# A change to a kernel

A Trainium2 kernel in raw Bass. Each change is traced through the code before it is run; then its result is given, and at the end why.

## The inputs

From the reference program:

~~~python
D_MODEL = 1024
BATCH = 1
SEQ = 256
DEPTH = 2
N_MIXERS = 2
HEAD_DIM = 64
N_HEADS = D_MODEL // HEAD_DIM
N_RWKV = (DEPTH + 1) // 2
N_MOBA = DEPTH // 2
DECAY_LORA = max(32, int(round(1.8 * D_MODEL ** 0.5 / 32)) * 32)
AAA_LORA = max(32, int(round(1.8 * D_MODEL ** 0.5 / 32)) * 32)
GATE_LORA = max(32, int(round(0.6 * D_MODEL ** 0.8 / 32)) * 32)
GN_EPS = HEAD_DIM * 1e-5
MOBA_BLOCK = 256
MOBA_TOPK = 3
Q_CHUNK = 128
ROPE_THETA = 10000.0
D_FF = -(-8 * D_MODEL // (3 * 256)) * 256
ALPHA = (2 * DEPTH) ** 0.25
BETA = (8 * DEPTH) ** -0.25
LN_EPS = 1e-5
DEPTH_2 = 1
N_MEM = 256
CONV_CH = D_MODEL
CONV_WIDTH = 31
N_HEADS_2 = 8
HEAD_DIM_2 = D_MODEL // N_HEADS_2
ATTN_W = N_HEADS_2 * HEAD_DIM_2
IDX_HEADS = 8
IDX_DIM = 64
TOPK_MAX = 256
Q_BLOCK = 128
X_HEADS = 4
X_HEAD_DIM = 128
X_W = X_HEADS * X_HEAD_DIM
D_FF_2 = 4 * D_MODEL
EPS = 1e-6
IN_SIZES = (CONV_CH, CONV_CH, ATTN_W, ATTN_W, ATTN_W, IDX_HEADS * IDX_DIM, IDX_DIM, IDX_HEADS, D_MODEL, D_MODEL)
def setup_inputs(seed=0):
    out = dict(first_inputs(seed))
    for name, value in second_inputs(seed + 1).items():
        if name != "x":
            out[name + "_2"] = value
    return out
def setup_inputs(seed=0):
    import zlib
    import numpy as np
    out = dict(_drawn_inputs(seed))
    spreads = {}
    factors = {'rwkv_w1': 5.401,
     'rwkv_w2': 5.311,
     'rwkv_a0': 4.056,
     'rwkv_k_k': 5.147,
     'rwkv_k_a': 3.688,
     'rwkv_gn_g': 3.933,
     'rwkv_gn_b': 6.626,
     'norm_mix_g_2': 3.373,
     'b_gate_2': 8.0,
     'conv_b_2': 3.853,
     'conv_ln_g_2': 7.099,
     'conv_ln_b_2': 7.965,
     'norm_x_g_2': 8.0,
     'norm_mem_g_2': 8.0,
     'norm_ffn_g_2': 9.617,
     'norm_final_g_2': 8.093}
    for name, (base, spread) in spreads.items():
        noise = np.random.default_rng([zlib.crc32(name.encode()), seed]).standard_normal(out[name].shape)
        drawn = base * np.exp(spread * noise) if base else spread * noise
        out[name] = __import__('jax').numpy.asarray(drawn.astype(out[name].dtype))
    for name, factor in factors.items():
        out[name] = (out[name] * factor).astype(out[name].dtype)
    return out
~~~

## The kernel

This version passes the check below. Parts that the changes do not touch are left out, as marked.

~~~python
from contextlib import ExitStack
import numpy as np
import concourse.bass as bass
from concourse import mybir
F32 = mybir.dt.float32
F32R = mybir.dt.float32r
ALU = mybir.AluOpType
ACT = mybir.ActivationFunctionType
AX = mybir.AxisListType.X
C = 1024
T = 256
KT = 8
# ... lines 13 to 18 left out
EPS = 1e-6
NEG = -1e30
TAKEN = -3e38
VECS = ['mu0', 'mu1', 'mu2', 'mu3', 'mu4', 'mu5', 'w0h', 'a0h', 'k_k', 'k_a', 'r_k',
        'mixg0', 'mixb0', 'ffng0', 'ffnb0', 'mixg1', 'mixb1', 'ffng1', 'ffnb1',
        'conv_b', 'cln_g', 'cln_b', 'nmix', 'nx', 'nmem', 'nffn', 'bgc', 'bga'] + [f'cw{i}' for i in range(31)]
# ... lines 25 to 30 left out
NCST = _at
# ... lines 32 to 59 left out
class Queue:
    def __init__(self, sem):
        self.sem = sem
# ... lines 63 to 65 left out
    def wait(self, *toks):
        for t in toks:
            if t is None:
                continue
            if isinstance(t, list):
                self.wait(*t)
                continue
            s, v = t
            if self.seen.get(id(s), 0) < v:
                self.seen[id(s)] = v
                self.items.append(lambda e, s=s, v=v: e.wait_ge(s, v))
    def op(self, f, toks, sig=True):
        self.wait(*toks)
        if not sig:
            self.items.append(f)
            return None
        self.n += 1
        s = self.sem
        self.items.append(lambda e: f(e).then_inc(s, 1))
        return (s, self.n)
    @property
    def last(self):
        return (self.sem, self.n) if self.n else None
    def tt(self, out, a, b, op, *after):
        return self.op(lambda e: e.tensor_tensor(out, a, b, op), after)
    def ts(self, out, a, s1, s2, op0, op1, *after):
        if op1 is None:
            return self.op(lambda e: e.tensor_scalar(out, a, s1, None, op0), after)
        return self.op(lambda e: e.tensor_scalar(out, a, s1, s2, op0, op1), after)
    def stt(self, out, a, s, b, op0, op1, *after):
        return self.op(lambda e: e.scalar_tensor_tensor(out=out, in0=a, scalar=s, in1=b, op0=op0, op1=op1), after)
    def act(self, out, a, func, *after, scale=1.0, bias=0.0, accum=None):
        if accum is None:
            return self.op(lambda e: e.activation(out, a, func, bias=bias, scale=scale), after)
        return self.op(lambda e: e.activation(out, a, func, bias=bias, scale=scale, accum_out=accum), after)
    def mm(self, out, l, r, start, stop, *after, sig=False):
        return self.op(lambda e: e.matmul(out, l, r, start=start, stop=stop), after, sig)
    def tr(self, out, a, ident, *after, sig=False):
# ... lines 104 to 109 stand in the diff
    def dma(self, q, out, src, *after):
        q.wait(*after)
        self.v += 16
        s = self.sem
        q.items.append(lambda e: e.dma_start(out, src).then_inc(s, 16))
        return (s, self.v)
NRING = 3
# ... lines 117 to 122 stand in the diff
        CB = ctx.enter_context(nc.sbuf_tensor("CB", [128, NCST], F32))
        VB = ctx.enter_context(nc.sbuf_tensor("VB", [128, len(VECS) * 8], F32))
        RG = ctx.enter_context(nc.sbuf_tensor("RG", [128, NRING, 2048], F32))
        Hb = ctx.enter_context(nc.sbuf_tensor("Hb", [128, 2048], F32))
        Sb = ctx.enter_context(nc.sbuf_tensor("Sb", [128, 2048], F32))
        Xb = ctx.enter_context(nc.sbuf_tensor("Xb", [128, 2048], F32))
        KX = ctx.enter_context(nc.sbuf_tensor("KX", [128, 4, 256], F32))
        VX = ctx.enter_context(nc.sbuf_tensor("VX", [128, 2, 512], F32))
        ST = ctx.enter_context(nc.sbuf_tensor("ST", [128, 512], F32))
        HV = ctx.enter_context(nc.sbuf_tensor("HV", [128, 16], F32))
        with nc.sbuf_tensor("PA", [128, NPA], F32) as PA:
            pass
        AH = ctx.enter_context(nc.sbuf_tensor("AH", [128, 2048], F32R))
        AL = ctx.enter_context(nc.sbuf_tensor("AL", [128, 2048], F32R))
        WH = ctx.enter_context(nc.sbuf_tensor("WH", [128, NW, 2048], F32R))
        WL = ctx.enter_context(nc.sbuf_tensor("WL", [128, NW, 2048], F32R))
        with nc.sbuf_tensor("PF", [128, 2048], F32) as PF, nc.sbuf_tensor("HH", [128, 2, 512], F32R) as HH, \
                nc.sbuf_tensor("HL", [128, 2, 512], F32R) as HL:
            pass
        PH = ctx.enter_context(nc.sbuf_tensor("PH", [128, NPA - NLOW], F32))
        PS = [ctx.enter_context(nc.psum_tensor(f"PS{i}", [128, 512], F32)) for i in range(8)]
        def sem(n):
            return ctx.enter_context(nc.semaphore(n))
# ... lines 146 to 158 stand in the diff
            o, w = CST[n]
            return CB[:, o:o + w]
        def vec(n, k):
            i = VECS.index(n) * 8 + k
            return VB[:, i:i + 1]
        ident = cst('ident')
        bank_free = [None] * 8
        class Piece:
            pass
        def load(*parts, split=False, early=False):
            i = st.at
            st.at += 1
            if st.plan is None:
                st.spec.append((parts, split, early))
# ... lines 173 to 181 stand in the diff
                return
            p.used = list(toks)
# ... lines 184 to 189 stand in the diff
                return RG[:, n, :] if n < 3 else PA[:, NPA - (n - 2) * 2048:NPA - (n - 3) * 2048]
            return RG[:, i % 3, :]
# ... lines 192 to 198 stand in the diff
                    prev = st.owner[key]
                    if prev is None or prev.raw_free() is not None:
                        p = Piece()
                        p.i, p.split, p.used, p.done = n, split, None, None
                        p.raw_free = lambda p=p: p.done if p.split else p.used
                        p.ap = slot_of(n, early)
                        if prev is not None:
                            D.wait(prev.raw_free())
                        for dst, src in parts:
                            p.tok = st.sems[key].dma(D, dst(p.ap), src)
# ... lines 209 to 213 left out
                if n <= i + 2 and n < len(st.pieces):
# ... lines 215 to 218 left out
                    elif st.wowner[st.wn % NW] is None or st.wowner[st.wn % NW].used is not None:
# ... lines 220 to 228 left out
                        st.wn += 1
                        st.prep_n += 1
                        moved = True
                if not moved:
# ... lines 233 to 241 stand in the diff
        def rk(ready, k):
            return ready[k // 2] if isinstance(ready, PerK) else ready
        def mm3(out, l, r, start, stop, *after, sig=False):
            (lh, ll), (rh, rl) = l, r
            E.mm(out, lh, rh, start, False, *after)
            E.mm(out, lh, rl, False, False)
            return E.mm(out, ll, rh, False, stop, sig=sig)
# ... lines 249 to 252 left out
        def act_kt(k, tt):
            return hl(lambda a_: a_[:, k * 256 + tt * 128:k * 256 + tt * 128 + 128])
        def wsl(pc, n, k, c0, c1):
            return v3(pc.h, n)[:, k, c0:c1], v3(pc.l, n)[:, k, c0:c1]
        def wcols(W, c0, n, k0=0, kn=KT):
            src = W[k0 * 128:(k0 + kn) * 128, c0:c0 + n].rearrange("(k p) n -> p k n", p=128)
            return (lambda r: r[:, 0:kn * n].rearrange("p (k n) -> p k n", k=kn)), src
        def v3(ap, n):
            return ap.rearrange("p (a n) -> p a n", n=n)
        def fence():
            toks = [V.last, S.last, G.last, E.last]
            for q in (V, S, G, E):
                q.wait(*toks)
            return toks
        H = Hb[:, :].rearrange("p (t c) -> p t c", t=2)
        S1 = Sb[:, :].rearrange("p (t c) -> p t c", t=2)
        XT = Xb[:, :].rearrange("p (k t) -> p k t", k=8)
        def mode_b(W, c0, npair, evac, banks, ready, rhs=None, nk=KT):
            for j in range(npair):
                pc = load(wcols(W, c0 + 256 * j, 256), split=rhs is None, early=rhs is not None)
                b = banks[j % len(banks)]
                for m in range(2):
                    for k in range(nk):
                        o_ = PS[b][:, m * 256:(m + 1) * 256]
                        if rhs is None:
                            t = mm3(o_, wsl(pc, 256, k, m * 128, m * 128 + 128), act_k(k), k == 0, k == nk - 1,
                                    pc.tok, bank_free[b], rk(ready, k), sig=(m == 1 and k == nk - 1))
                        else:
                            t = E.mm(o_, v3(pc.ap, 256)[:, k, m * 128:(m + 1) * 128], rhs(k),
                                     k == 0, k == nk - 1, pc.tok, bank_free[b], rk(ready, k), sig=(m == 1 and k == nk - 1))
                free(pc, t)
                bank_free[b] = evac(j, PS[b][:, :].rearrange("p (m t) -> p m t", m=2), t)
        def mode_a(W, c0, nhalf, evac, banks, ready, lhs=None, nk=KT):
            for h in range(nhalf):
                bb = [banks[(2 * h + tt) % len(banks)] for tt in range(2)]
                for kp in range(nk // 4):
                    pc = load(wcols(W, c0 + 512 * h, 512, 4 * kp, 4), split=lhs is None, early=lhs is not None)
                    for tt in range(2):
                        for k in range(4):
# ... lines 292 to 295 left out
                            else:
                                t = E.mm(PS[bb[tt]][:, :], lhs(kk, tt), v3(pc.ap, 512)[:, k, :], *args, sig=(k == 3))
                        if kk == nk - 1:
                            bank_free[bb[tt]] = evac(h, tt, PS[bb[tt]][:, :], t)
# ... lines 300 to 313 stand in the diff
                    pv = PS[bk][:, m * 256:(m + 1) * 256]
                    if kp % 2 == 0 and g is not None:
                        e = S.act(dst[:, k, :], pv, ACT.Identity, t, scale=vec(g, k), bias=(vec(b, k) if b else 0.0))
                    elif g is not None:
# ... lines 318 to 327 left out
                if split:
                    sl = slice(kp * 512, kp * 512 + 512)
# ... lines 330 to 332 left out
                else:
                    toks.append(rel)
            return toks
        def rstd_of(var, o, eps, scale, ready):
            t = V.ts(o, var, scale, eps, ALU.mult, ALU.add, ready)
# ... lines 338 to 348 stand in the diff
                b = banks[2 * tt + h]
                e = V.stt(S1[:, tt, sl], H[:, tt, sl], ALPHA, PS[b][:, :], ALU.mult, ALU.add, toks[2 * tt + h], G.last, extra)
# ... lines 351 to 359 stand in the diff
                e = part(tt, 1)
                e = V.op(lambda q, o=ST[:, 8 + 2 * tt:10 + 2 * tt], i=ST[:, 16 + 12 * tt:28 + 12 * tt]: q.bn_aggr(o, i),
                         (V.last,))
                r = rstd_of(ST[:, 9 + 2 * tt:10 + 2 * tt], ST[:, 2 + tt:3 + tt], LN_EPS, 1.0, e)
                n.append(V.ts(S1[:, tt, :], S1[:, tt, :], ST[:, 8 + 2 * tt:9 + 2 * tt], ST[:, 2 + tt:3 + tt],
                              ALU.subtract, ALU.mult, r))
            pc = load((lambda r_: r_[:, 0:1024], gi.broadcast_to([128, 1024])),
                      (lambda r_: r_[:, 1024:2048], bi.broadcast_to([128, 1024])))
            x = to_chan(S1, XT, n, [0, 1, 2, 3], gname, bname)
            for tt in range(2):
                e = G.tt(H[:, tt, :], S1[:, tt, :], pc.ap[:, 0:1024], ALU.mult, n, pc.tok)
# ... lines 371 to 397 stand in the diff
                        e = V.op(lambda qq, o=s[:, 0:2], x=PS[b][:, :].rearrange("p (t s) -> p t s", t=2):
                                 qq.tensor_reduce(o, x, AX, ALU.max), (t, sm_free.get(i - 2)))
                        src = PS[b][:, :]
                    e = V.ts(s[:, 2:4], s[:, 0:2], -scale, None, ALU.mult, None, e)
                    for tt in range(2):
                        lo, hi = sp[tt]
                        x = S.act(P[:, i % 2, lo:hi], src[:, lo:hi], ACT.Exp, e, p_free.get(i - 2), scale=scale,
                                  bias=s[:, 2 + tt:3 + tt], accum=s[:, 4 + tt:5 + tt])
# ... lines 406 to 412 left out
                if 1 <= i <= nh:
# ... lines 414 to 426 left out
                    pt_t[h] = x
                if i >= 2:
                    h = i - 2
# ... lines 430 to 436 stand in the diff
                        t = E.mm(PS[b][parts, 0:256], v(h, 1), pt[:, 256:512], False, True, sig=True)
                    pt_free[h] = t
                    if last:
# ... lines 440 to 446 stand in the diff
            F = 256 * n
            hfree, gfree, ht = {}, {}, {}
            def down(j):
                pd = load(wcols(w_down, 0, 1024, 2 * j, 2), split=True)
# ... lines 451 to 487 left out
            return t
        def finish(src, ready):
# ... lines 490 to 501 stand in the diff
                r = area[:, o:o + n]
                o += n
# ... lines 504 to 507 left out
            VV = take(2048).rearrange("p (t c) -> p t c", t=2)
            YY = take(2048).rearrange("p (t c) -> p t c", t=2)
# ... lines 510 to 517 left out
            XX = take(2048).rearrange("p (k t) -> p k t", k=8)
# ... lines 519 to 521 left out
            TA = take(256)
            cs = take(516).rearrange("p (a t) -> p a t", t=129)
# ... lines 524 to 559 stand in the diff
            slot, t = mix(2, 5)
            wv = v3(pg.ap[:, 0:1280], 160)
# ... lines 562 to 568 stand in the diff
            bank_free[5] = bank_free[6] = low
            bank_free[7] = bank_free[3] = sgt
            vs, vt_ = mix(3, 3)
            vv_t = []
            def ev_v(h, tt, b, t):
                x = S.act(VV[:, tt, h * 512:h * 512 + 512], b, ACT.Copy, t)
                vv_t.append(x)
                return x
            mode_a(a['w_rkv'][2], 0, 2, ev_v, [0, 1, 2, 4], vt_, lhs=lambda k, tt: XM[vs][:, k, tt * 128:tt * 128 + 128])
# ... lines 578 to 583 stand in the diff
            bon_t, yps = [], []
# ... lines 585 to 595 left out
            for j in range(4):
# ... lines 597 to 603 left out
                toks = []
                for W, sl, b, rdy in ((W_K, ks, kb, kt_), (W_R, rs, rb, rt_)):
                    pc = load(wcols(W, 256 * j, 256), early=True)
                    wv = v3(pc.ap, 256)
# ... lines 608 to 614 stand in the diff
                if j == 3:
                    xm_free[ks], xm_free[rs] = tk, tr
                if j:
                    bonus(j - 1)
                for m in range(2):
                    k = 2 * j + m
                    sl = slice(m * 256, m * 256 + 256)
# ... lines 622 to 627 left out
                              e.tensor_tensor_scan(o_, cst('ones'), d1, 0.0, ALU.mult, ALU.add), (y, mset, prev))
# ... lines 629 to 641 left out
                for m in range(2):
                    k = 2 * j + m
                    sl = slice(m * 256, m * 256 + 256)
                    xk = S.act(kk[:, sl], PS[kb][:, sl], ACT.Copy, scale=vec('k_k', k))
# ... lines 646 to 651 stand in the diff
                y = V.op(lambda e: e.reciprocal(sg, sg), (y,))
                y = V.tt(kk, kk, sg, ALU.mult, y)
                x = S.act(rS, PS[rb][:, :], ACT.Copy, tr, prev, bon_t[-1] if bon_t else None)
# ... lines 655 to 664 left out
                for m in range(2):
                    k = 2 * j + m
                    sl = slice(m * 256, m * 256 + 256)
# ... lines 668 to 670 left out
                for m in range(2):
                    k = 2 * j + m
                    sl = slice(m * 256, m * 256 + 256)
# ... lines 674 to 679 stand in the diff
            AT = take(8192).rearrange("p (i s t) -> p i s t", i=16, s=4)
# ... lines 681 to 898 left out
            QQ = take(2048).rearrange("p (k t) -> p k t", k=8)
            KK = take(2048).rearrange("p (k t) -> p k t", k=8)
            VV = take(2048).rearrange("p (t c) -> p t c", t=2)
            OT = take(2048).rearrange("p (k t) -> p k t", k=8)
            raw = [take(512) for _ in range(2)]
            rc = [take(512) for _ in range(2)]
            TMP = take(3072)
# ... lines 906 to 945 stand in the diff
            t = ffn(a['ffn_w_in'][1], a['ffn_w_down'][1], 11, True, x1)
            residual_ln([4, 5, 6, 7], t, a['lnfg'][1:2, :], a['lnfb'][1:2, :], 'ffng1', 'ffnb1')
            if debug == 'layer1':
                return finish(H, G.last)
            fence()
            nrm = rms_norm(H, None)
            xt = to_chan(S1, XT, nrm, [0, 1, 2, 3], 'nmix')
            o = 0
            UB = take(8 * 286).rearrange("p (k t) -> p k t", k=8)
            CV = take(2048).rearrange("p (k t) -> p k t", k=8)
            QQ = take(2048).rearrange("p (k t) -> p k t", k=8)
            KK = take(2048).rearrange("p (k t) -> p k t", k=8)
# ... lines 958 to 964 stand in the diff
            sgb = [TMP[:, i * 512:(i + 1) * 512] for i in range(2)]
            QI = TMP[:, 1024:2048].rearrange("p (k t) -> p k t", k=4)
            KI = TMP[:, 2048:2304]
            RL = [TMP[:, 2304:2688], TMP[:, 2688:3072]]
# ... lines 969 to 975 stand in the diff
                def tap(i):
                    def f():
                        if i == 30:
                            tok[:] = [V.ts(CV[:, k, :], UB[:, k, 30:286], vec('cw30', k), vec('conv_b', k), ALU.mult, ALU.add, *tok)]
                        else:
                            tok[:] = [V.stt(CV[:, k, :], UB[:, k, i:i + 256], vec(f'cw{i}', k), CV[:, k, :],
                                            ALU.mult, ALU.add, *tok)]
                        conv_done[:] = tok
# ... lines 984 to 1015 left out
                def ev(j, b, t):
                    q_t.append(S.act(dst[:, 2 * j:2 * j + 2, :], b, ACT.Copy, t))
                    return q_t[-1]
# ... lines 1019 to 1057 left out
            y = V.tt(SC, SC, cst('cmask'), ALU.add, y)
            sel = [y]
# ... lines 1060 to 1065 stand in the diff
                lo, hi = sp[tt]
                m8 = ST[:, 200 + 8 * tt:208 + 8 * tt]
# ... lines 1068 to 1070 left out
            ops.append(later(lambda y: V.ts(SC, SC, TAKEN, None, ALU.is_equal, None, y)))
            ops.append(later(lambda y: V.tt(SC, SC, cst('c01'), ALU.mult, y)))
            ops.append(later(lambda y: V.ts(SC, SC, -1.0, -NEG, ALU.add, ALU.mult, y)))
# ... lines 1074 to 1079 stand in the diff
            mode_a(W, 4096, 2, ev_v3, [4, 5, 6, 7], xt)
            def ev_gate(dst, bname):
                def ev(j, b, t):
                    for m in range(2):
                        k = 2 * j + m
# ... lines 1085 to 1118 stand in the diff
                    d = dst[:, 2 * j:2 * j + 2, :]
# ... lines 1120 to 1129 stand in the diff
                hx.append(V.tt(hs, hs, b, ALU.add, t))
                return hx[-1]
            hx = []
            mode_a(a['w_mix_out'], 0, 2, add_h, [4, 6, 5, 7], sa_)
            if debug == 'mix2':
                return finish(H, hx)
            nrm = rms_norm(H, hx)
# ... lines 1137 to 1144 stand in the diff
            nrm = rms_norm(H, hx)
            x1 = to_chan(S1, XT, nrm, [0, 1, 2, 3], 'nffn')
# ... lines 1147 to 1152 left out
                    add_h(h, tt, PS[4 + 2 * tt + h][:, :], t[2 * tt + h])
            pc = load((lambda r: r[:, 0:1024], a['nfin'].broadcast_to([128, 1024])))
# ... lines 1155 to 1172 stand in the diff
        @block.vector
        def _(e):
# ... lines 1175 to 1177 left out
        def _(e):
# ... lines 1179 to 1181 left out
        def _(e):
# ... lines 1183 to 1234 left out
~~~

## The check

Each version is built for the chip and then run in the instruction-level simulator with its race detector on. The run must end, and the outputs must be finite and agree with the reference within bounds. A version can fail by a data race, a semaphore race, a deadlock, NaN or inf, wrong values, a read of memory that it has not written, or a refusal by the build. The simulator fills memory that was never written with NaN and refuses most reads of bytes that still belong to an earlier tile.

## Change 1, to the kernel above

~~~diff
--- before.py
+++ after.py
@@ -104,6 +104,8 @@
         return self.op(lambda e: e.transpose(out, a, ident), after, sig)
 class PerK(list):
     pass
+class PerT(list):
+    pass
 class Counter:
     def __init__(self, sem):
         self.sem, self.v = sem, 0
@@ -117,6 +119,7 @@
 NW = 3
 NLOW = 4096 + 2 * NW * 2048
 NPA = NLOW + 18080
+HVI = VECS.index('w0h') * 8
 def build(nc, a, out, debug=None):
     ctx = ExitStack()
     with ctx:
@@ -146,13 +149,14 @@
         names = ("s_dve", "s_act", "s_pool", "s_pe", "s_sp")
         V, S, G, E, D = (Queue(sem(n)) for n in names)
         s_c = Counter(sem("s_const"))
+        s_v = Counter(sem("s_vec"))
         s_io = Counter(sem("s_io"))
         s_x = Counter(sem("s_x"))
         s_out = Counter(sem("s_out"))
         class Stream:
             plan, at, dma_n, prep_n, wn, rate = None, 0, 0, 0, 0, 0
         st = Stream()
-        st.beside = []
+        st.beside, st.hooks, st.limit = [], [], 10 ** 6
         st.spec, st.pieces, st.owner, st.wowner = [], [], [None] * 5, [None] * NW
         st.sems = [Counter(sem(f"s_ring{i}")) for i in range(5)]
         def cst(n):
@@ -173,9 +177,11 @@
                 p = Piece()
                 p.i, p.tok, p.ap, p.h, p.l = i, None, RG[:, 0, :], WH[:, 0, :], WL[:, 0, :]
                 background()
+                hook()
                 return p
             pump(i)
             background()
+            hook()
             return st.pieces[i]
         def free(p, *toks):
             if st.plan is None:
@@ -184,6 +190,9 @@
         def background(n=None):
             for _ in range(min(st.rate if n is None else n, len(st.beside))):
                 st.beside.pop(0)()
+        def hook():
+            for f in (st.hooks.pop(0) if st.hooks else ()):
+                f()
         def slot_of(i, early):
             if early:
                 n = i % 5
@@ -192,7 +201,7 @@
         def pump(i):
             while True:
                 moved = False
-                if st.dma_n < len(st.plan):
+                if st.dma_n < min(len(st.plan), st.limit):
                     n = st.dma_n
                     parts, split, early = st.plan[n]
                     key = (n % 5) if early else (n % 3)
@@ -233,9 +242,9 @@
                     break
             assert i < st.prep_n, i
         def split_act(src, ready):
-            ts_ = []
-            for c in range(2):
-                sl = slice(c * 1024, c * 1024 + 1024)
+            ts_ = PerK()
+            for c in range(4):
+                sl = slice(c * 512, c * 512 + 512)
                 x = S.act(AH[:, sl], src[:, sl], ACT.Copy, ready, E.last)
                 ts_.append(V.tt(AL[:, sl], src[:, sl], AH[:, sl].bitcast(F32), ALU.subtract, x))
             return ts_
@@ -300,14 +309,17 @@
                     free(pc, t)
         def to_chan(src, dst, ready, banks, g=None, b=None, split=True):
             toks = PerK()
+            tr_t = []
+            for tt in range(2):
+                for k in range(KT):
+                    bk, m = banks[k // 2], k % 2
+                    rdy = ready[tt] if isinstance(ready, PerT) else ready
+                    t = E.tr(PS[bk][:, (2 * m + tt) * 128:(2 * m + tt + 1) * 128],
+                             src[:, tt, k * 128:(k + 1) * 128], ident, rdy, bank_free[bk], sig=(m == 1 and tt == 1))
+                    if t:
+                        tr_t.append(t)
             for kp in range(4):
-                bk = banks[kp % len(banks)]
-                for m in range(2):
-                    for tt in range(2):
-                        k = 2 * kp + m
-                        t = E.tr(PS[bk][:, (2 * m + tt) * 128:(2 * m + tt + 1) * 128],
-                                 src[:, tt, k * 128:(k + 1) * 128], ident, ready, bank_free[bk],
-                                 sig=(m == 1 and tt == 1))
+                bk, t = banks[kp], tr_t[kp]
                 rel = []
                 for m in range(2):
                     k = 2 * kp + m
@@ -338,11 +350,13 @@
             t = S.act(o, o, ACT.Sqrt, t)
             return V.op(lambda e: e.reciprocal(o, o), (t,))
         def rms_norm(src, ready):
-            ts_ = []
-            for tt in range(2):
-                ts_.append(S.act(S1[:, tt, :], src[:, tt, :], ACT.Square, ready, accum=ST[:, tt:tt + 1]))
-            r = rstd_of(ST[:, 0:2], ST[:, 2:4], EPS, 1.0 / C, ts_)
-            return [V.ts(S1[:, tt, :], src[:, tt, :], ST[:, 2 + tt:3 + tt], None, ALU.mult, None, r) for tt in range(2)]
+            S.act(ST[:, 4:5], cst('ones')[:, 0:1], ACT.Sqrt)
+            e = [S.act(S1[:, 0, :], src[:, 0, :], ACT.Square, ready, V.last, G.last, E.last, accum=ST[:, 0:1])]
+            e.append(V.op(lambda q: q.tensor_tensor_reduce(S1[:, 1, :], src[:, 1, :], src[:, 1, :], 1.0, 0.0, ALU.mult,
+                                                           ALU.add, ST[:, 1:2]), (ready, G.last, E.last, S.last)))
+            r = [rstd_of(ST[:, tt:tt + 1], ST[:, 2 + tt:3 + tt], EPS, 1.0 / C, e[tt]) for tt in range(2)]
+            return PerT(V.ts(S1[:, tt, :], src[:, tt, :], ST[:, 2 + tt:3 + tt], None, ALU.mult, None, r[tt])
+                        for tt in range(2))
         def residual_ln(banks, toks, gi, bi, gname, bname, halves_first=False, extra=None):
             def part(tt, h):
                 sl = slice(h * 512, h * 512 + 512)
@@ -351,9 +365,10 @@
                 bank_free[b] = e
                 o_ = ST[:, 16 + 12 * tt + 6 * h:22 + 12 * tt + 6 * h]
                 return V.op(lambda q, o=o_, i=S1[:, tt, sl]: q.bn_stats(o, i), (e,))
+            S.act(ST[:, 4:5], cst('ones')[:, 0:1], ACT.Sqrt)
             if halves_first:
                 part(0, 0), part(1, 0)
-            n = []
+            n = PerT()
             for tt in range(2):
                 if not halves_first:
                     part(tt, 0)
@@ -371,27 +386,27 @@
                 e = G.tt(H[:, tt, :], H[:, tt, :], pc.ap[:, 1024:2048], ALU.add, e)
             free(pc, e)
             return x
-        def attention(nh, q, k, v, outp, od, scale, causal, tmp, ready, mask=None, mask_tok=None, banks=(0, 1, 2, 3, 4, 5)):
+        def attention(nh, q, k, v, outp, od, scale, causal, tmp, ready, ready_v, outs, mask=None, mask_tok=None,
+                      banks=(0, 1, 2, 3, 4, 5)):
             W = 384 if causal else 512
             Sm, P, PT = (v3(tmp[:, i * 1024:(i + 1) * 1024], 512) for i in range(3))
             sp = [(0, 128), (128, 384)] if causal else [(0, 256), (256, 512)]
             stt_ = ST[:, 64:64 + 16].rearrange("p (s n) -> p s n", n=8)
             sc_t, sm_free, p_t, p_free, pt_t, pt_free = {}, {}, {}, {}, {}, {}
-            outs = []
             for i in range(nh + 2):
                 if i < nh:
                     b = banks[i % 2]
                     for tt in range(2):
                         lo, hi = sp[tt]
                         t = E.mm(PS[b][:, lo:hi], q(i)[:, tt * 128:tt * 128 + 128], k(i)[:, 0:hi - lo], True, True,
-                                 bank_free[b], ready, sig=(tt == 1))
+                                 bank_free[b], ready(i), sig=(tt == 1))
                     s = stt_[:, i % 2, :]
                     if mask is not None:
                         for tt in range(2):
                             lo, hi = sp[tt]
                             e = V.op(lambda qq, o=Sm[:, i % 2, lo:hi], x=PS[b][:, lo:hi], m=mask[:, lo:hi], ac=s[:, tt:tt + 1]:
                                      qq.tensor_tensor_reduce(o, x, m, 1.0, TAKEN, ALU.add, ALU.max, ac),
-                                     (t, mask_tok, sm_free.get(i - 2)))
+                                     (t, mask_tok and mask_tok(), sm_free.get(i - 2)))
                         bank_free[b] = e
                         src = Sm[:, i % 2, :]
                     else:
@@ -430,7 +445,7 @@
                     parts, dst, last = outp(h)
                     b = banks[4 + (h // od) % 2]
                     pt = PT[:, h % 2, :]
-                    E.mm(PS[b][parts, 0:256], v(h, 0), pt[:, 0:256], True, False, pt_t[h], bank_free[b])
+                    E.mm(PS[b][parts, 0:256], v(h, 0), pt[:, 0:256], True, False, pt_t[h], bank_free[b], ready_v(h))
                     if causal:
                         t = E.mm(PS[b][parts, 128:256], v(h, 1), pt[:, 256:384], False, True, sig=True)
                     else:
@@ -440,7 +455,7 @@
                         x = S.act(dst, PS[b][:, 0:256], ACT.Copy, t)
                         bank_free[b] = x
                         outs.append(x)
-            return outs
+                yield
         def ffn(w_in, w_down, n, gated, ready):
             GT = v3(PF[:, 0:1024], 512)
             HT = v3(PF[:, 1024:2048], 512)
@@ -490,12 +505,11 @@
             t = s_out.dma(D, out[0].rearrange("(t p) c -> p t c", p=128), src, ready)
             D.wait(t)
         def run():
-            s_c.dma(D, CB[:, :], a['cst'])
-            tm = s_io.dma(D, H, a['mem'].rearrange("(t p) c -> p t c", p=128))
+            tvec = s_v.dma(D, VB[:, :], a['vec'])
             tx = s_x.dma(D, XT, a['xT'].rearrange("(k p) t -> p k t", p=128))
-            tc = s_c.dma(D, VB[:, :], a['vec'])
-            for q in (V, S, G, E):
-                q.wait(tc)
+            for q in (V, S):
+                q.wait(tvec)
+            V.ts(HV[:, :], VB[:, HVI:HVI + 16], 0.5, None, ALU.mult, None)
             o = 0
             def take(n):
                 nonlocal o
@@ -524,36 +538,38 @@
             EE = take(516).rearrange("p (a t) -> p a t", t=129)
             EI, sg, aa, kS, rS, kk = (take(512) for _ in range(6))
             assert o <= NLOW - 2048
-            nrm = rms_norm(H, [tm])
-            MT = YY.rearrange("p t c -> p (t c)").rearrange("p (k t) -> p k t", k=8)
-            mt = to_chan(S1, MT, nrm, [4, 5, 6, 7], 'nmem', split=False)
-            def ev_kx(j, b, t):
-                return S.act(KX[:, 2 * j:2 * j + 2, :], b, ACT.Copy, t)
-            mode_b(a['wx_kv'], 0, 2, ev_kx, [0, 1], mt, rhs=lambda k: MT[:, k, :])
-            def ev_vx(h, tt, b, t):
-                return S.act(VX[:, tt, :], b, ACT.Copy, t)
-            mode_a(a['wx_kv'], 512, 1, ev_vx, [2, 3], mt, lhs=lambda k, tt: MT[:, k, tt * 128:tt * 128 + 128])
-            w = V.tt(XX[:, :, 1:256], XT[:, :, 0:255], XT[:, :, 1:256], ALU.subtract, tx)
-            w = V.ts(XX[:, :, 0:1], XT[:, :, 0:1], -1.0, None, ALU.mult, None, w)
+            w = V.ts(XX[:, :, 0:1], XT[:, :, 0:1], -1.0, None, ALU.mult, None, tx)
+            ww = [V.tt(XX[:, 2 * k:2 * k + 2, 1:256], XT[:, 2 * k:2 * k + 2, 0:255], XT[:, 2 * k:2 * k + 2, 1:256],
+                       ALU.subtract, w) for k in range(4)]
             mset = G.op(lambda e: e.memset(cs[:, :, 0:1], 0.0), ())
             xm_free = [None] * 2
             def mix(i, n):
                 slot = i % 2
+                ts_ = PerK()
                 for k in range(KT):
                     t = V.stt(XM[slot][:, k, :], XX[:, k, :], vec(f'mu{n}', k), XT[:, k, :], ALU.mult, ALU.add,
-                              w, xm_free[slot])
-                return slot, t
+                              ww[k // 2], xm_free[slot])
+                    if k % 2:
+                        ts_.append(t)
+                return slot, ts_
+            st.limit = 2
             pc = load((lambda r: v3(r[:, 0:512], 64), a['w1'].rearrange("(k p) n -> p k n", p=128)),
                       (lambda r: v3(r[:, 512:1024], 64), a['a1'].rearrange("(k p) n -> p k n", p=128)), early=True)
             pg = load((lambda r: v3(r[:, 0:1280], 160), a['g1'].rearrange("(k p) n -> p k n", p=128)), early=True)
+            st.limit = 5
+            if st.plan is not None:
+                pump(1)
+            tm = s_io.dma(D, H, a['mem'].rearrange("(t p) c -> p t c", p=128))
+            tcst = s_c.dma(D, CB[:, :], a['cst'])
             s_io.dma(D, P2[0:64, 0:1024], a['w2'])
             p2t = s_io.dma(D, P2[0:64, 1024:2048], a['a2'])
+            st.limit = 10 ** 6
             for i, (n, fn, dst) in enumerate([(1, ACT.Tanh, TW), (4, ACT.Copy, TA)]):
                 slot, t = mix(i, n)
                 wv = v3(pc.ap[:, i * 512:(i + 1) * 512], 64)
                 for k in range(KT):
                     e = E.mm(PS[5 + i][0:64, 0:256], wv[:, k, :], XM[slot][:, k, :], k == 0, k == 7,
-                             t, pc.tok, bank_free[5 + i], sig=(k == 7))
+                             rk(t, k), pc.tok, bank_free[5 + i], sig=(k == 7))
                 xm_free[slot] = e
                 low = S.act(dst[0:64, :], PS[5 + i][0:64, 0:256], fn, e)
             free(pc, e)
@@ -562,7 +578,7 @@
             for m, (c0, c1) in enumerate([(0, 128), (128, 160)]):
                 for k in range(KT):
                     e = E.mm(PS[7 - 4 * m][0:c1 - c0, 0:256], wv[:, k, c0:c1], XM[slot][:, k, :],
-                             k == 0, k == 7, t, pg.tok, bank_free[7 - 4 * m], sig=(k == 7))
+                             k == 0, k == 7, rk(t, k), pg.tok, bank_free[7 - 4 * m], sig=(k == 7))
                 sgt = S.act(SG[0:c1 - c0, m, :], PS[7 - 4 * m][0:c1 - c0, 0:256], ACT.Sigmoid, e)
             free(pg, e)
             xm_free[slot] = e
@@ -578,6 +594,17 @@
             xm_free[vs] = E.last
             ks, kt_ = mix(4, 2)
             rs, rt_ = mix(5, 0)
+            for q in (V, S, G, E):
+                q.wait(tcst)
+            nrm = rms_norm(H, [tm])
+            MT = YY.rearrange("p t c -> p (t c)").rearrange("p (k t) -> p k t", k=8)
+            mt = to_chan(S1, MT, nrm, [5, 6, 7, 3], 'nmem', split=False)
+            mem_ev = []
+            def project_memory():
+                mode_b(a['wx_kv'], 0, 2, lambda j, b, t: mem_ev.append((KX[:, 2 * j:2 * j + 2, :], b, 0 + j, t)),
+                       [0, 1], mt, rhs=lambda k: MT[:, k, :])
+                mode_a(a['wx_kv'], 512, 1, lambda h, tt, b, t: mem_ev.append((VX[:, tt, :], b, 4 + tt, t)),
+                       [4, 5], mt, lhs=lambda k, tt: MT[:, k, tt * 128:tt * 128 + 128])
             W_K, W_R, W_V = a['w_rkv'][1], a['w_rkv'][0], a['w_rkv'][2]
             w2v, a2v = P2[0:64, 0:1024], P2[0:64, 1024:2048]
             prev = None
@@ -608,7 +635,7 @@
                     for m in range(2):
                         for k in range(KT):
                             t = E.mm(PS[b][:, m * 256:m * 256 + 256], wv[:, k, m * 128:m * 128 + 128], XM[sl][:, k, :],
-                                     k == 0, k == 7, pc.tok, rdy, bank_free[b], sig=(m == 1 and k == 7))
+                                     k == 0, k == 7, pc.tok, rk(rdy, k), bank_free[b], sig=(m == 1 and k == 7))
                     free(pc, t)
                     toks.append(t)
                 tk, tr = toks
@@ -646,6 +673,8 @@
                 xq = S.act(sg, kk, ACT.Square, xk, y2)
                 bank_free[kb] = xk
                 t = E.mm(PS[6][:, :], cst('bones'), sg, True, True, xq, bank_free[6], sig=True)
+                if j == 3:
+                    project_memory()
                 x = S.act(sg, PS[6][:, :], ACT.Sqrt, t)
                 bank_free[6] = x
                 y = V.ts(sg, sg, 1e-12, None, ALU.max, None, x)
@@ -674,6 +703,8 @@
                     yp = V.stt(rS[:, sl], rS[:, sl], vec('r_k', k), kS[:, sl], ALU.mult, ALU.mult, y)
                 prev = V.last
                 yps.append(yp)
+            for o_, i_, b, t in mem_ev:
+                bank_free[b] = S.act(o_, i_, ACT.Copy, t)
             t = bonus(3)
             fence()
             o = 0
@@ -906,40 +937,79 @@
             W = a['moba_w_qkv']
             cosb = cst('cos').unsqueeze(1).broadcast_to([128, 2, 256])
             sinb = cst('sin').unsqueeze(1).broadcast_to([128, 2, 256])
-            rope_t = []
-            raw_free = [None, None]
-            def rope(dst):
-                def ev(j, b, t):
-                    x = S.act(raw[j % 2].rearrange("p (m t) -> p m t", m=2), b, ACT.Copy, t, raw_free[j % 2])
-                    pb = 2 + j % 2
-                    t2 = E.mm(PS[pb][:, :], cst('perm'), raw[j % 2], True, True, x, bank_free[pb], sig=True)
-                    g = G.tt(rc[j % 2].rearrange("p (m t) -> p m t", m=2), raw[j % 2].rearrange("p (m t) -> p m t", m=2),
-                             cosb, ALU.mult, x, raw_free[j % 2])
-                    d = dst[:, 2 * j:2 * j + 2, :]
-                    y = V.tt(d, PS[pb][:, :].rearrange("p (m t) -> p m t", m=2), sinb, ALU.mult, t2)
-                    bank_free[pb] = y
-                    y = V.tt(d, d, rc[j % 2].rearrange("p (m t) -> p m t", m=2), ALU.add, y, g)
-                    raw_free[j % 2] = [y, t2]
-                    rope_t.append(y)
+            rope_t, raw_free, pend = {}, [None, None], []
+            def rope(dst, name, j):
+                n_ = 2 * j + (name == 'k')
+                def ev(_, b, t):
+                    bk = 4 + n_ % 4
+                    u = n_ % 2
+                    x = S.act(raw[u].rearrange("p (m t) -> p m t", m=2), b, ACT.Copy, t, raw_free[u])
+                    g = G.tt(rc[u].rearrange("p (m t) -> p m t", m=2), raw[u].rearrange("p (m t) -> p m t", m=2),
+                             cosb, ALU.mult, x, raw_free[u])
+                    def turn_():
+                        t2 = E.mm(PS[bk][:, :], cst('perm'), raw[u], True, True, x, sig=True)
+                        d = dst[:, 2 * j:2 * j + 2, :]
+                        y = V.tt(d, PS[bk][:, :].rearrange("p (m t) -> p m t", m=2), sinb, ALU.mult, t2)
+                        bank_free[bk] = y
+                        y = V.tt(d, d, rc[u].rearrange("p (m t) -> p m t", m=2), ALU.add, y, g)
+                        raw_free[u] = [y, t2]
+                        rope_t[name, j] = y
+                    if pend:
+                        pend.pop()()
+                    pend.append(turn_)
                     return x
                 return ev
-            mode_b(W, 0, 4, rope(QQ), [0, 1], x1)
-            mode_b(W, 1024, 4, rope(KK), [0, 1], None)
-            vt = []
-            def ev_v2(h, tt, b, t):
-                vt.append(S.act(VV[:, tt, h * 512:h * 512 + 512], b, ACT.Copy, t))
-                return vt[-1]
-            mode_a(W, 2048, 2, ev_v2, [4, 5, 6, 7], None)
+            vt = {}
+            def ev_v2(h):
+                def ev(_, tt, b, t):
+                    vt[h] = S.act(VV[:, tt, h * 512:h * 512 + 512], b, ACT.Copy, t)
+                    return vt[h]
+                return ev
             def hp(h):
                 return slice(64 * (h % 2), 64 * (h % 2) + 64)
-            outs = attention(16, lambda h: QQ[hp(h), h // 2, :], lambda h: KK[hp(h), h // 2, :],
-                             lambda h, s: VV[:, s, h * 64:h * 64 + 64],
-                             lambda h: (hp(h), OT[:, h // 2, :], h % 2 == 1), 2, 0.125, True, TMP,
-                             [rope_t[-1], vt[-1]], mask=cst('cmask'))
-            toks = []
-            sa = split_act(OT.rearrange("p k t -> p (k t)"), outs)
-            mode_a(a['moba_w_o'], 0, 2, lambda h, tt, b, t: toks.append(t), [4, 6, 5, 7], sa)
-            toks = [toks[0], toks[2], toks[1], toks[3]]
+            outs = []
+            steps = attention(16, lambda h: QQ[hp(h), h // 2, :], lambda h: KK[hp(h), h // 2, :],
+                              lambda h, s: VV[:, s, h * 64:h * 64 + 64],
+                              lambda h: (hp(h), OT[:, h // 2, :], h % 2 == 1), 2, 0.125, True, TMP,
+                              lambda h: [rope_t['q', h // 4], rope_t['k', h // 4]], lambda h: vt[h // 8], outs,
+                              mask=cst('cmask'), banks=(0, 1, 2, 2, 3, 3))
+            def step():
+                next(steps)
+            mode_a(W, 2048, 1, ev_v2(0), [0, 1], x1)
+            two = [step, step]
+            st.hooks = [[], [], [], two, two, two, two, [lambda: pend.pop()()], two, two]
+            for j in range(4):
+                if j == 3:
+                    mode_a(W, 2560, 1, ev_v2(1), [6, 7], x1)
+                mode_b(W, 256 * j, 1, rope(QQ, 'q', j), [4 + 2 * j % 4], x1)
+                mode_b(W, 1024 + 256 * j, 1, rope(KK, 'k', j), [5 + 2 * j % 4], x1)
+            pend.pop()()
+            sa = PerK()
+            OTf = OT.rearrange("p k t -> p (k t)")
+            def split_heads(c):
+                sl = slice(c * 512, c * 512 + 512)
+                x = S.act(AH[:, sl], OTf[:, sl], ACT.Copy, outs, e_done)
+                sa.append(V.tt(AL[:, sl], OTf[:, sl], AH[:, sl].bitcast(F32), ALU.subtract, x))
+            e_done = E.last
+            split_heads(0)
+            split_heads(1)
+            toks = [None] * 4
+            st.hooks = [[], [step, step, step]]
+            for kp in range(2):
+                for h in range(2):
+                    pc = load(wcols(a['moba_w_o'], 512 * h, 512, 4 * kp, 4), split=True)
+                    for tt in range(2):
+                        b = 4 + 2 * tt + h
+                        for k in range(4):
+                            kk_ = 4 * kp + k
+                            t = mm3(PS[b][:, :], act_kt(kk_, tt), wsl(pc, 512, k, 0, 512), kk_ == 0, kk_ == 7,
+                                    pc.tok, bank_free[b], rk(sa, kk_), sig=(k == 3))
+                        toks[2 * tt + h] = t
+                    free(pc, t)
+                if kp == 0:
+                    step(), step(), step()
+                    split_heads(2)
+                    split_heads(3)
             x1 = residual_ln([4, 5, 6, 7], toks, a['lnmg'][1:2, :], a['lnmb'][1:2, :], 'mixg1', 'mixb1', True)
             if debug == 'moba':
                 return finish(H, G.last)
@@ -958,7 +1028,7 @@
             VV = take(2048).rearrange("p (t c) -> p t c", t=2)
             GC = take(2048).rearrange("p (k t) -> p k t", k=8)
             GA = take(2048).rearrange("p (k t) -> p k t", k=8)
-            OT = UB.rearrange("p k t -> p (k t)")[:, 0:2048].rearrange("p (k t) -> p k t", k=8)
+            OT = QQ
             TMP = take(3072)
             WI = take(16)
             SC = take(384)
@@ -969,7 +1039,7 @@
             W = a['w_in2']
             z = G.op(lambda e: e.memset(UB[:, :, 0:30], 0.0), ())
             conv_t = []
-            st.rate = 6
+            st.rate = 8
             conv_done = []
             def conv(k):
                 tok = [conv_t[k // 2], z]
@@ -1060,6 +1130,7 @@
             def later(f):
                 def g_():
                     sel[0] = f(sel[0])
+                    sel.append(None)
                 return g_
             ops = []
             for tt in range(2):
@@ -1074,6 +1145,7 @@
             st.beside[:] = st.beside[:31] + ops + st.beside[31:]
             mode_b(W, 2048, 4, ev_to(QQ), [0, 1], xt)
             mode_b(W, 3072, 4, ev_to(KK), [2, 3], xt)
+            qk_t = q_t[-1]
             def ev_v3(h, tt, b, t):
                 q_t.append(S.act(VV[:, tt, h * 512:h * 512 + 512], b, ACT.Copy, t))
                 return q_t[-1]
@@ -1085,34 +1157,42 @@
                         q_t.append(S.act(dst[:, k, :], b[:, m, :], ACT.Sigmoid, t, bias=vec(bname, k)))
                     return q_t[-1]
                 return ev
-            mode_b(W, 5704, 4, ev_gate(GC, 'bgc'), [0, 1], xt)
-            mode_b(W, 6728, 4, ev_gate(GA, 'bga'), [2, 3], xt)
-            while sum(1 for _ in st.beside) > 0:
-                background()
-            cv = conv_done + cp
+            v_t = q_t[-1]
+            while len(sel) <= len(ops):
+                background(1)
             sel_t = sel[0]
-            outs = attention(8, lambda h: QQ[:, h, :], lambda h: KK[:, h, :], lambda h, s: VV[:, s, h * 128:h * 128 + 128],
-                             lambda h: (slice(0, 128), OT[:, h, :], True), 1, 128 ** -0.5, True, TMP,
-                             [q_t[-1], cv], mask=SC, mask_tok=sel_t)
+            outs = []
+            steps = attention(8, lambda h: QQ[:, h, :], lambda h: KK[:, h, :], lambda h, s: VV[:, s, h * 128:h * 128 + 128],
+                              lambda h: (slice(0, 128), OT[:, h, :], True), 1, 128 ** -0.5, True, TMP,
+                              lambda h: qk_t, lambda h: v_t, outs, mask=SC, mask_tok=lambda: sel_t)
+            st.hooks = [[lambda: next(steps)] * n_ for n_ in (1, 1, 1, 1, 1, 1, 2, 2)]
+            mode_b(W, 5704, 4, ev_gate(GC, 'bgc'), [6, 7], xt)
+            mode_b(W, 6728, 4, ev_gate(GA, 'bga'), [6, 7], xt)
             sa_ = split_act(OT.rearrange("p k t -> p (k t)"), outs)
             CVf = CV.rearrange("p k t -> p (k t)")
-            for k in range(KT):
-                t = E.mm(PS[6][:, 0:256], cst('ones'), CV[:, k, :], k == 0, k == 7, cv, bank_free[6], sig=(k == 7))
-            mean = QQ[:, 0, :]
-            x = V.ts(mean, PS[6][:, 0:256], 1.0 / C, None, ALU.mult, None, t, outs)
-            y = V.tt(CV, CV, mean.unsqueeze(1).broadcast_to([128, 8, 256]), ALU.subtract, x)
-            SQC = Sb[:, :]
-            x = S.act(SQC, CVf, ACT.Square, y)
-            for k in range(KT):
-                t = E.mm(PS[6][:, 256:512], cst('ones'), SQC[:, k * 256:k * 256 + 256], k == 0, k == 7, x, sig=(k == 7))
-            rst = QQ[:, 1, :]
-            y = V.ts(rst, PS[6][:, 256:512], 1.0 / C, EPS, ALU.mult, ALU.add, t)
-            bank_free[6] = y
-            y = S.act(rst, rst, ACT.Sqrt, y)
-            y = V.op(lambda e: e.reciprocal(rst, rst), (y,))
-            y = V.tt(CV, CV, rst.unsqueeze(1).broadcast_to([128, 8, 256]), ALU.mult, y)
-            for k in range(KT):
-                cv = S.act(CV[:, k, :], CV[:, k, :], ACT.Silu, y, scale=vec('cln_g', k), bias=vec('cln_b', k))
+            mean, rst, SQC = KK[:, 0, :], KK[:, 1, :], Sb[:, :]
+            cl = {}
+            def conv_mean():
+                while st.beside:
+                    background(1)
+                cv = conv_done + cp
+                for k in range(KT):
+                    t = E.mm(PS[4][:, 0:256], cst('ones'), CV[:, k, :], k == 0, k == 7, cv, bank_free[4], sig=(k == 7))
+                x = V.ts(mean, PS[4][:, 0:256], 1.0 / C, None, ALU.mult, None, t, outs)
+                bank_free[4] = x
+                y = V.tt(CV, CV, mean.unsqueeze(1).broadcast_to([128, 8, 256]), ALU.subtract, x)
+                cl['x'] = S.act(SQC, CVf, ACT.Square, y)
+            def conv_var():
+                for k in range(KT):
+                    t = E.mm(PS[5][:, 0:256], cst('ones'), SQC[:, k * 256:k * 256 + 256], k == 0, k == 7, cl['x'],
+                             bank_free[5], sig=(k == 7))
+                y = V.ts(rst, PS[5][:, 0:256], 1.0 / C, EPS, ALU.mult, ALU.add, t)
+                bank_free[5] = y
+                y = S.act(rst, rst, ACT.Sqrt, y)
+                y = V.op(lambda e: e.reciprocal(rst, rst), (y,))
+                y = V.tt(CV, CV, rst.unsqueeze(1).broadcast_to([128, 8, 256]), ALU.mult, y)
+                for k in range(KT):
+                    cl['cv'] = S.act(CV[:, k, :], CV[:, k, :], ACT.Silu, y, scale=vec('cln_g', k), bias=vec('cln_b', k))
             gm = []
             def ev_mul(dst):
                 def ev(j, b, t):
@@ -1120,10 +1200,16 @@
                     gm.append(V.tt(d, d, b, ALU.mult, t))
                     return gm[-1]
                 return ev
+            st.hooks = [[], [conv_mean], [conv_var], []]
             mode_b(a['w_attn_out'], 0, 4, ev_mul(GA), [0, 1], sa_)
-            sa_ = split_act(CVf, cv)
-            mode_b(a['w_conv_out'], 0, 4, ev_mul(GC), [2, 3], sa_)
-            gm.append(V.tt(GA, GA, GC, ALU.add, gm[-1]))
+            sa_ = split_act(CVf, cl['cv'])
+            def ev_sum(j, b, t):
+                d = GC[:, 2 * j:2 * j + 2, :]
+                x = V.tt(d, d, b, ALU.mult, t)
+                d2 = GA[:, 2 * j:2 * j + 2, :]
+                gm.append(V.tt(d2, d2, d, ALU.add, x))
+                return x
+            mode_b(a['w_conv_out'], 0, 4, ev_sum, [2, 3], sa_)
             sa_ = split_act(GA.rearrange("p k t -> p (k t)"), gm[-1])
             def add_h(h, tt, b, t):
                 hs = H[:, tt, h * 512:h * 512 + 512]
@@ -1137,8 +1223,12 @@
             xt = to_chan(S1, XT, nrm, [0, 1, 2, 3], 'nx')
             QX = QQ
             mode_b(a['wx_q'], 0, 2, ev_to(QX), [4, 5], xt)
-            outs = attention(4, lambda h: QX[:, h, :], lambda h: KX[:, h, :], lambda h, s: VX[:, s, h * 128:h * 128 + 128],
-                             lambda h: (slice(0, 128), OT[:, h, :], True), 1, 128 ** -0.5, False, TMP, [q_t[-1]])
+            outs = []
+            qx_t = q_t[-1]
+            for _ in attention(4, lambda h: QX[:, h, :], lambda h: KX[:, h, :], lambda h, s: VX[:, s, h * 128:h * 128 + 128],
+                               lambda h: (slice(0, 128), OT[:, h, :], True), 1, 128 ** -0.5, False, TMP,
+                               lambda h: qx_t, lambda h: None, outs):
+                pass
             hx = []
             sa_ = split_act(OT.rearrange("p k t -> p (k t)"), outs)
             mode_a(a['wx_o'], 0, 2, add_h, [4, 6, 5, 7], sa_, nk=4)
@@ -1155,18 +1245,15 @@
             nrm = rms_norm(H, hx)
             fin = V.tt(S1, S1, pc.ap[:, 0:1024].unsqueeze(1).broadcast_to([128, 2, 1024]), ALU.mult, nrm, pc.tok)
             finish(S1, fin)
-        def prologue():
-            i = VECS.index('w0h') * 8
-            return V.ts(HV[:, :], VB[:, i:i + 16], 0.5, None, ALU.mult, None, (s_c.sem, 32))
         for dry in (True, False):
-            S.wait(prologue())
+            st.hooks, st.limit = [], 10 ** 6
             run()
             if dry:
                 st.plan = st.spec
                 st.at = 0
                 for q in (V, S, G, E, D):
                     q.reset()
-                for c in (s_c, s_x, s_io, s_out):
+                for c in (s_c, s_v, s_x, s_io, s_out):
                     c.v = 0
                 bank_free[:] = [None] * 8
         block = ctx.enter_context(nc.Block())
~~~

### Trace

**Step 1. The hunks in order.**
- `PerT` class; constant `HVI`.
- Semaphore `s_vec` (`s_v`); `st.hooks`, `st.limit`; `hook()` after every `load`; `pump` capped by `st.limit`.
- `split_act` goes from 2 to 4 chunks, with `PerK` tokens.
- `to_chan` runs tt outer and k inner over four banks.
- `rms_norm` and `residual_ln` gain a Sqrt into ST[:,4:5]. `rms_norm` puts row 1 on Vector by `tensor_tensor_reduce`, with one rstd per row.
- `attention` becomes a generator taking `ready(i)`, `ready_v(h)` and `outs`.
- Start of `run`: VB on `s_v`, then xT; HV is computed there. CB, H, w2 and a2 go out after the first five pieces.
- `mix` gives `PerK`; the memory norm moves behind the V projection, with banks 5,6,7,3; `project_memory` runs at j == 3 on banks 0,1,4,5.
- Moba: rope is deferred in `pend`, on banks 4 to 7; attention steps ride in hooks; `split_heads`.
- Layer 2: OT = QQ, rate 8, hooks with gates on banks 6,7, conv norm on banks 4,5, `ev_sum`.
- Prologue removed.

**Step 2. HV.** `V.ts(HV...)` has no token argument, but V executed `q.wait(tvec)` just before. S may read HV later without naming it. S waits on PE tokens whose matmuls wait on `mix` tokens of V, and those counts exceed the HV count on `s_dve`. That chain puts HV before any S act fed from the low-rank matmuls. Each of `s_v` and `s_x` carries one DMA (value 16).

**Step 3. The DMA queue at the start.** D's items are: VB (s_v 16), xT (s_x 16); `load(pc)` with limit 2 issues pieces 0 and 1; `pump(1)` with limit 5 issues at most pieces 2, 3 and 4. All five owners begin as None, so for early pieces no `D.wait` is added. Then:
- `tm = s_io.dma(D, H, ...)`: token (s_io, 16);
- `tcst = s_c.dma(D, CB...)`: (s_c, 16);
- `s_io.dma(D, P2[0:64, 0:1024], a['w2'])`: (s_io, 32);
- `p2t = s_io.dma(D, ..., a['a2'])`: (s_io, 48).

`Counter.dma` adds only the waits passed as `*after`, and none are passed. So three DMAs on `s_io` are in flight together.

**Step 4. Who waits on `s_io` at 16?** `nrm = rms_norm(H, [tm])` makes S wait `s_io >= 16` in the Square of row 0, and V wait the same in the reduce of row 1. Could an earlier wait cover it? `seen` would drop it only if that engine had already waited on `s_io` for 16 or more. `p2t` is for the w2/a2 operands, whose views `w2v, a2v` are made after this point, and no printed earlier op waits on it. The inserted `q.wait(tcst)` is on `s_c`.

The Trainium skill's DMA page says that a semaphore counts up to 16 engines finishing independently, and that with two DMAs in flight on one semaphore a wait for the first can pass on the second's early completions. It also says that completion is not FIFO per issuing engine. Here increments of H, w2 and a2 can together reach 16 while part of H is absent. Nothing printed orders w2 behind a wait for `tm`.

**Step 5. Was this so before?** Before, `tm` was issued first and six loads stood before w2: four of wx_kv, then `pc` and `pg`. Piece 5 reuses slot 0, so D waited for piece 0's matmul token, and that matmul follows `mt`, which follows the wait on `tm`. At that time H had landed before w2 was issued. The change moves wx_kv behind and removes that link.

**Step 6. `rms_norm`.** Is the reduce called legally? Its argument order matches the one in `attention`. Both inputs are the same slice of H, so they start in the same quadrant. S1 and ST hazards: S waits V, G, E; V waits G, E, S. The Sqrt into ST[:,4:5] reads CB, covered by `tcst` on S. Rows use ST 0..3, disjoint from 4.

**Step 7. `to_chan`.** Signals fall at tt=1 with m=1, so k=1,3,5,7: four tokens, tr_t[0..3] for banks[0..3]. These transposes do not accumulate, so the interleaving is harmless. Memory banks 5 and 6 wait `low`; banks 7 and 3 wait `sgt`.

**Step 8. `project_memory`.** `mem_ev.append` returns None, so `bank_free` of 0,1,4,5 is None until the copies after the loop. Does a later user enter, or does `rb` at j=3 lie among these banks before its rS copy? The choice of `kb, rb` and the body of `bonus` are left out. Whether anything writes YY (MT) before j=3 is likewise unseen. No finding rests here.

**Step 9. Moba hooks.** `mode_a(W,2048)` precedes the hook list, so index 0 is q0, 1 k0, 2 q1, 3 k1. At index 3, k0 was turned in q1's evac, so heads 0,1 find their keys. Index 5 (k2's load) starts heads 4,5; k1 was turned in q2's evac. Index 7 pops k2; indices 8 and 9 run heads 8 to 11. That is 12 steps, then 3 and 3, giving 18 = nh+2. `split_heads(0)` and `(1)` need heads 0 to 7; 12 steps finish heads 0 to 9. Banks 4 to 7 stay clear of attention's 0 to 3 while w_o accumulates.

**Step 10. Layer 2.** Steps 6×1+2+2 = 10 = 8+2. OT[:,h] is written at step h+2, after head h's scores were consumed through P and PT, so QQ[:,h] is free. Gates on 6,7 miss attention's 0 to 5. Mean and rst in KK wait `outs`. `cl['cv']` is set at the third load, before its use.

**Step 11. Weighing.** The hook counts and bank choices close. The one fault that likely follows from printed lines is the wait `s_io >= 16`, with H, w2 and a2 all sent on `s_io`. It is present on every schedule, since D has no wait between the three. The version is expected to be reported for a semaphore race at the memory norm. Stale H data would be only its consequence. The remaining doubt is whether the detector treats one queue's increments as ordered, and the unseen banks of step 8.

Verdict before the run: it fails with a semaphore race (chance of passing: 22 in 100).

### Result

The version passed the check.

## Why change 1 passed

A near version failed with a semaphore race:

~~~text
SemaphoreRace: SP (I-12735) increments semaphore 105:s_const from 16 to 32 and is not ordered after Activation (I-2365)'s wait for it >= 16, which can be met by SP (I-12726) (incremented it to 16) and also by this update: on hardware the wait may pass after either.
~~~

From that version to this one:

~~~diff
--- before.py
+++ after.py
@@ -150,4 +150,5 @@
         V, S, G, E, D = (Queue(sem(n)) for n in names)
         s_c = Counter(sem("s_const"))
+        s_v = Counter(sem("s_vec"))
         s_io = Counter(sem("s_io"))
         s_x = Counter(sem("s_x"))
@@ -505,5 +506,5 @@
             D.wait(t)
         def run():
-            tvec = s_c.dma(D, VB[:, :], a['vec'])
+            tvec = s_v.dma(D, VB[:, :], a['vec'])
             tx = s_x.dma(D, XT, a['xT'].rearrange("(k p) t -> p k t", p=128))
             for q in (V, S):
@@ -1253,5 +1254,5 @@
                 for q in (V, S, G, E, D):
                     q.reset()
-                for c in (s_c, s_x, s_io, s_out):
+                for c in (s_c, s_v, s_x, s_io, s_out):
                     c.v = 0
                 bank_free[:] = [None] * 8
~~~

The easiest break was an early wait on a semaphore that a later DMA also raises. V and S run `q.wait(tvec)` before anything else, while CB is sent only after the first pieces. In the near version both DMAs used `s_c`: VB raised it to 16 and CB to 32. Nothing made CB's increment follow Activation's wait for 16, as the message says of I-12735 and I-2365.

Here `tvec = s_v.dma(...)` gives VB a semaphore with a single increment of 16, and `tcst` is then the only DMA on `s_c`. The added reset of `s_v` keeps the real pass's token at 16. Without it the counter would carry the dry run's 16 and the token would be 32, which no DMA reaches (not run).

The rule follows from the message: where a wait may pass after either of two updates, the one not meant must be ordered after that wait, or after the increments that the wait counted.

The `s_io` trio was not reported. Its wait for 16 comes only in `rms_norm(H, [tm])`, behind the V projection and behind `q.wait(tcst)`, whose DMA D sends after H's. The skill's DMA page warns against two in-flight DMAs sharing a semaphore, so the pass does not settle this for the chip.

The trace in hindsight. Step 11 went wrong. Step 3 traced "(s_io, 16)", "(s_io, 32)" and "(s_io, 48)" correctly and step 4 cited the right warning. Step 11 then called the fault "present on every schedule" and predicted a report. That assumed, unchecked, that the simulator flags shared counts wherever the wait sits.

The printed order shows otherwise. D issues H, w2 and a2 with no wait among them. The first printed wait on `tm` follows three low-rank products, four V pieces and two further `mix` calls. It also follows `q.wait(tcst)`, and D sends CB behind H. The shared `s_io` is not a certain simulator failure.

Step 2 noted that `s_v` and `s_x` carry one DMA each, but did not say that the early `q.wait(tvec)` made this separation, or an order for CB's increment, necessary. The counts in steps 7, 9 and 10 recount correctly, including 12 + 3 + 3 = 18 and 6 + 2 + 2 = 10.

To carry over. When a change delays one DMA behind an early wait on another, check that the two do not share a semaphore. Where they do share one and no earlier wait covers the increment waited for, find what orders the later increment after the wait or after the increments that the wait counts.
